# A change to a kernel

A Trainium2 kernel in raw Bass. Each change is traced through the code before it is run; then its result is given, and at the end why.

## The inputs

From the reference program:

~~~python
D_MODEL = 2048
BATCH = 1
SEQ = 256
DEPTH = 1
DEC_BATCH = 8
DEC_SEQ = 8
PAST_LEN = 256
PAGE_SIZE = 128
N_HEADS = 16
HEAD_DIM = D_MODEL // N_HEADS
KV_HEADS = 4
Q_PER_KV = N_HEADS // KV_HEADS
IDX_HEADS = 16
IDX_DIM = 64
TOPK_MAX = 256
Q_BLOCK = 64
N_BUCKETS = 32
MAX_DISTANCE = 128
HG_EXPAND = 128
HG_HEADS = D_MODEL // HG_EXPAND
HG_DK = HG_EXPAND
HG_DV = D_MODEL // HG_HEADS
HG_CHUNK = 32
MEM_LEN = 256
X_HEADS = 4
X_HEAD_DIM = D_MODEL // X_HEADS
D_FF = 11 * D_MODEL // 4
CONV_W = 3
EPS = 1e-6
A_WIDTH = N_HEADS * HEAD_DIM
KV_WIDTH = KV_HEADS * HEAD_DIM
B_WIDTH = HG_HEADS * HG_DV
HG_KWIDTH = HG_HEADS * HG_DK
MERGE_WIDTH = A_WIDTH
MIX_SIZES = (A_WIDTH, KV_WIDTH, KV_WIDTH, IDX_HEADS * IDX_DIM, IDX_HEADS, IDX_DIM,
             HG_KWIDTH, HG_KWIDTH, B_WIDTH, B_WIDTH, MERGE_WIDTH, MERGE_WIDTH)
MIX_WIDTH = sum(MIX_SIZES)
kernel_name = 'hybrid_dsa_hgrn2_memxattn_convffn_step'
~~~

The reference program's inputs, by name, type and shape:

~~~text
x_prompt: float32 [1, 256, 2048]
x_sample: float32 [8, 8, 2048]
mem_prompt: float32 [1, 256, 2048]
cache_k: float32 [1, 20, 128, 4, 128]
cache_v: float32 [1, 20, 128, 4, 128]
cache_idx_k: float32 [1, 20, 128, 64]
cache_mem_k: float32 [1, 8, 256, 4, 512]
cache_mem_v: float32 [1, 8, 256, 4, 512]
state_hgrn: float32 [1, 8, 16, 128, 128]
state_conv: float32 [1, 8, 2, 5632]
page_table: int32 [8, 2]
rel_bias: float32 [32, 16]
hg_lb: float32 [2, 2048]
g_pre_mix: float32 [1, 2048]
w_in: float32 [1, 2048, 16464]
hg_norm: float32 [1, 2048]
w_out: float32 [1, 2048, 2048]
g_post_mix: float32 [1, 2048]
g_pre_x: float32 [1, 2048]
g_mem: float32 [1, 2048]
w_xq: float32 [1, 2048, 2048]
w_xk: float32 [1, 2048, 2048]
w_xv: float32 [1, 2048, 2048]
w_xo: float32 [1, 2048, 2048]
g_post_x: float32 [1, 2048]
g_pre_ffn: float32 [1, 2048]
w_up: float32 [1, 2048, 11264]
conv_w: float32 [1, 3, 5632]
conv_b: float32 [1, 5632]
w_down: float32 [1, 5632, 2048]
g_post_ffn: float32 [1, 2048]
~~~

## The kernel

This version passes the check below. Parts that the changes do not touch are left out, as marked.

~~~python
import math
from contextlib import ExitStack
import numpy as np
import concourse.bass as bass
from concourse import mybir
FP32 = mybir.dt.float32
FP32R = mybir.dt.float32r
I32 = mybir.dt.int32
ALU = mybir.AluOpType
ACT = mybir.ActivationFunctionType
AX = mybir.AxisListType
P = 128
D = 2048
KD = D // P
SEQ = 256
DB, DT = 8, 8
NS = DB * DT
T = SEQ + NS
MEM = 256
PAGE = 128
NPG = 2
PAST = PAGE * NPG
POOL = 20
KVH, QPK, H = 4, 4, 16
IDX = 64
L_S = PAST + DT
TOPK_P, TOPK_S = 64, 66
PAD_S = -TOPK_S % 8
NB, NHG = 32, 16
XH, XD = 4, 4
FF = 5632
FT = FF // P
LV = 7
LVS = 3
R = 4
DOWN_K = FT // R
ARENA = 53184 - R * KD * P - KD * T
EPS = 1e-6
NEG = -1e30
O_Q, O_K, O_V, O_IQ, O_IW, O_IK = 0, 2048, 2560, 3072, 4096, 4112
O_HQ, O_HF, O_HI, O_HG, O_GA, O_GB = 4176, 6224, 8272, 10320, 12368, 14416
DIST0 = PAST + DT - 1
NDIST = 392
PAR_ROWS = (P, 120, 88)
PAR_DMAS = 14
BIAS_DMAS = 1 + 2 * H
HEAD_STEPS = 41
def parameter_rows(A):
    vec = [(0, 16 * i, A[n]) for i, n in enumerate(("g_pre_mix", "hg_norm", "g_post_mix", "g_pre_x", "g_mem",
                                                    "g_post_x", "g_pre_ffn", "g_post_ffn"))]
    vec += [(1, 0, A["hg_lb"][0:1]), (1, 16, A["hg_lb"][1:2]), (1, 32, A["conv_b"]), (1, 76, A["conv_w"][0, 0:1]),
            (2, 0, A["conv_w"][0, 1:2]), (2, 44, A["conv_w"][0, 2:3])]
    return [(g, r, v.rearrange("o (k p) -> (o k) p", p=P)) for g, r, v in vec]
CONST = {}
# ... lines 55 to 60 left out
NCONST = _at
def shape_constants():
    c = np.zeros((P, NCONST), np.float32)
    def put(name, a):
        o, n = CONST[name]
        a = np.asarray(a, np.float32).reshape(a.shape[0], n)
        c[:a.shape[0], o:o + n] = a
# ... lines 68 to 100 left out
    def __init__(self, eng, sem):
        self.eng, self.sem, self.base, self.n = eng, sem, 0, 0
    def did(self, ins):
        ins.then_inc(self.sem, 1)
        self.n += 1
    def sync(self):
        self.eng.wait_ge(self.sem, self.base + self.n)
    def then(self, ins):
        self.did(ins)
        self.sync()
    def enter(self, it, per):
        self.start, self.per = self.base + self.n, per
        self.base, self.n = self.start + it * per, 0
    def leave(self, count):
        assert self.n == self.per, (self.n, self.per)
        self.base, self.n = self.start + count * self.per, 0
def hybrid_layer(nc, A, O, const_dram):
    ctx = ExitStack()
    with ctx:
        def sem(name):
            return ctx.enter_context(nc.semaphore(name))
        ds = bass.ds
        ring_at = -(-nc.sbuf_base // 64) * 64
        ring = ctx.enter_context(nc.sbuf_tensor("ring", [P, R, KD, P], FP32))[:]
        h_at = ring_at + 4 * R * KD * P
        hT = ctx.enter_context(nc.sbuf_tensor("h", [P, KD, T], FP32))[:]
        arena_at = h_at + 4 * KD * T
        arena = ctx.enter_context(nc.sbuf_tensor("arena", [P, ARENA], FP32))
        pages = ctx.enter_context(nc.sbuf_tensor("pages", [1, DB * NPG], I32))
        psum = ctx.enter_context(nc.psum_tensor("psum", [P, 8 * 512], FP32))
        bias_dram = nc.dram_tensor("bias_by_distance", (H, P, NDIST), FP32, kind="Internal").ap()
        top = [0]
        def take(*shape):
            n = int(np.prod(shape))
            a = arena[:, top[0]:top[0] + n]
            top[0] += n
            assert top[0] <= ARENA
            if len(shape) == 2:
                a = a.rearrange("p (a b) -> p a b", a=shape[0])
            elif len(shape) == 3:
                a = a.rearrange("p (a b c) -> p a b c", a=shape[0], b=shape[1])
            return a
        def alias(name, offset, *shape):
            return nc.alloc_sbuf_tensor_at(name, [P] + list(shape), FP32R, offset=offset)[:]
        h_lo = alias("h_low", h_at, KD, T)
        w_lo = alias("w_low", ring_at, R, KD, P)
        SPLIT_AT = ARENA - KD * T - 2 * KD * P
        x_hi = alias("x_high", arena_at + 4 * SPLIT_AT, KD, T)
        w_hi = alias("w_high", arena_at + 4 * (SPLIT_AT + KD * T), 2, KD, P)
        def bank(i, n=1):
            return psum[:, 512 * i:512 * (i + n)]
        consts = take(NCONST)
        def const(name, rows=P):
            o, n = CONST[name]
            return consts[0:rows, o:o + n]
        ident, ones = const("ident"), const("ones")
        level = const("level").rearrange("p (l t) -> p l t", l=8)
        level_s = const("level_s", NS).rearrange("p (l t) -> p l t", l=4)
        causal = const("causal").rearrange("p (a k) -> p a k", a=2)
        par = take(3, P)
        head_par = take(NHG, 3)
        conv_par = take(FT, 4)
        xT = take(KD, T)
        small = take(64)
        sqacc = take(T)
        rstd = take(T)
        var = take(T)
        ntmp = take(T)
        sqbuf = take(2, T)
        BASE = top[0]
        G_PRE_MIX, G_HG, G_POST_MIX, G_PRE_X, G_MEM, G_POST_X, G_PRE_FFN, G_POST_FFN = \
            [par[:, 0, 16 * i:16 * i + 16] for i in range(8)]
        zq_lo = alias("zq_low", arena_at + 4 * top[0], KD, T)
        zq = take(KD, T)
        MIX = top[0]
        kT = take(KVH, T)
        vN = take(3, 512)
        sel_p = take(2, SEQ)
        sel_s = take(T)
        key_out = take(3, 512)
        ik_out = take(3, IDX)
        mT = take(KD, MEM)
        mem_out = take(2, 512)
        C0 = top[0] - 1024
        top[0] = C0
        iqT = take(8, T)
        w_ik = take(KD, 144)
        ikz = take(2, SEQ)
        ikd = take(T)
        iwT = take(T)
# ... lines 191 to 200 left out
        work = take(PAD_S + L_S)
        best = take(8)
        top[0] = C0
        x_rows = take(3, D)
        TA = top[0]
        top[0] = C0 - 1024 - 4096
        top[0] = C0 + 1024
        toep = take(H, SEQ)
        bias_s = take(T)
        qs = take(QPK, SEQ)
        vs = take(2, P)
        bm = take(2, 384)
        prob = take(2, 384)
        probT = take(2, 384)
        smx = take(8, 4)
        ktp = take(KVH, PAST)
        q_b = take(2, H, DT)
        rep_b = take(2, P)
        rel_sb = take(H)
        dist_sb = take(NDIST)
        top[0] = C0 - 4096
        k_page = take(2, NPG, 512)
        v_page = take(2, NPG, 512)
        logit = take(2, 384)
        top[0] = TA
        m_rows = take(2, D)
        junk = hT.rearrange("p a b -> p (a b)")[:, 0:D]
        diag = take(5, P)
        par_rows = zq.rearrange("p a b -> p (a b)")[:, 0:384].rearrange("p (g c) -> p g c", g=3)
        top[0] = MIX
# ... lines 231 to 254 left out
        top[0] = CONST["causal"][0]
# ... lines 256 to 258 left out
        top[0] = BASE
        qx = take(KD, T)
        top[0] = MIX + KD * T
        kx = take(2, 2, D)
        assert top[0] <= SPLIT_AT
        top[0] = CONST["level"][0]
        kxT = take(2, XD, P)
        top[0] = MIX
# ... lines 267 to 273 left out
        top[0] = BASE
        yT = take(FT, T)
        top[0] = BASE + 3 * D
        conv_rows = take(FF)
        assert top[0] <= BASE + FT * T
        top[0] = CONST["level"][0]
# ... lines 280 to 282 left out
        top[0] = BASE + FT * T
# ... lines 284 to 296 left out
        top[0] = BASE
        y_rows = take(3, D)
        S = {n: sem(n) for n in """
# ... lines 300 to 305 left out
            bias_mm bias_evac bias_stored bias_loaded
            q_staged v_staged bm_ready s_mm s_read s_max s_exp s_prob p_T p_evac pv_mm o_evac
            kv_loaded0 kv_loaded1 kt_T kt_evac b_staged
            f_ready logf_ready d_ready e_ready qk_ready a_mm aT_ready ke_T keN_ready s1_mm s1_ready st_mm
            vm_ready o_mm osq_ready ss_mm v_ready r_seed st_ready state_sent head_done pcol_ready
            sold_loaded0 sold_loaded1
            n_sum n_mm n_var n_seed n_t n_x n_sq n_h slab_hi slab_lo in_hi in_lo h_low v_T v_evac y_high y_low
            kx_loaded0 kx_loaded1 kx_T kx_edve kx_eact kx_used sx_evac sx_T sx_max sx_exp sx_prob sx_pT sx_pevac
            px_max px_exp px_prob px_T px_evac vx_mm vx_evac
            conv_loaded conv_T conv_evac ctx_ready c_ready g_ready y_done cn_T cn_evac xo_T xo_edve xo_eact final_sent
            """.split()}
        N = type("Semaphores", (), S)
        slab_ready = [sem(f"slab{j}_ready") for j in range(R)]
# ... lines 319 to 322 left out
        B_IQ, B_K, B_V, B_QQ, B_MEM = 0, 8, 12, 16, 32
        B_HG = 64
        B_OUT = B_HG + 6 * NHG
        B_XQ, B_XO = B_OUT + KD, B_OUT + 2 * KD
        B_UP = B_XO + KD
        B_DOWN = B_UP + 2 * FT
        B_END = B_DOWN + R * KD
        IN_HG, IN_OUT = 0, 4
        IN_XQ = IN_OUT + 4
        IN_XO = IN_XQ + KD
        IN_UP = IN_XO + 4
        FREE = 2
        ATT_S = float(P) ** -0.5
        X_S = float(512) ** -0.5
        TOK = [(0, P), (P, P), (SEQ, NS)]
# ... lines 338 to 345 left out
        new_mk = O["new_mem_k_prompt"][0, 0].rearrange("(m p) h d -> p m (h d)", p=P)
        new_mv = O["new_mem_v_prompt"][0, 0].rearrange("(m p) h d -> p m (h d)", p=P)
# ... lines 348 to 353 left out
        def two_back(it, per, g):
            return it * per + max(g - 1, 0)
# ... lines 356 to 361 left out
            def slab(s, j, src):
                sp.wait_ge(N.slab_used, s - (R - 1))
                sp.dma_start(ring[:, j], src).then_inc(slab_ready[j], 16)
            def stretch(s0, tiles, w, col):
                with sp.Fori(0, tiles // R) as it:
                    for j in range(R):
                        slab(it * R + s0 + j, j, w[:, :, ds(it * (R * P) + col + j * P, P)])
# ... lines 369 to 436 left out
        def _(pe):
            mm, tr = nc.tensor.matmul, nc.tensor.transpose
            def project(s0, tiles, rhs, n=T):
                with pe.Fori(0, tiles // R) as it:
                    for j in range(R):
                        pe.wait_ge(slab_ready[j], it * 16 + 16 * (s0 // R + 1))
                        pe.wait_ge(N.bank_free, it * R + s0 + j + FREE - 1)
                        for k in range(KD):
                            last = mm(bank(j % 2)[:, 0:n], ring[:, j, k, :], rhs[:, k, :], start=k == 0, stop=k == KD - 1)
                        last.then_inc(N.slab_used, 1)
            def three_products(j, n, lo, split, count):
                out = bank(j % 2)[:, 0:T]
                pe.wait_ge(N.slab_hi, n)
                for k in range(KD):
                    mm(out, w_hi[:, j % 2, k, :], x_hi[:, k, :], start=k == 0, stop=False)
                pe.wait_ge(N.slab_lo, n)
                for k in range(KD):
                    mm(out, w_lo[:, j, k, :], x_hi[:, k, :], start=False, stop=False)
                pe.wait_ge(split, count)
                for k in range(KD):
                    last = mm(out, w_hi[:, j % 2, k, :], lo[:, k, :], start=False, stop=k == KD - 1)
                return last
            def project_split(s0, tiles, lo, split, count):
                with pe.Fori(0, tiles // R) as it:
                    for j in range(R):
                        pe.wait_ge(N.bank_free, it * R + s0 + j + FREE - 1)
                        three_products(j, it * R + s0 - B_HG + j + 1, lo, split, count).then_inc(N.slab_used, 1)
            def project_rows(s_ready, j, free, xx, tiles):
                pe.wait_ge(slab_ready[j], s_ready)
                pe.wait_ge(N.bank_free, free)
                for m, (t0, rows) in enumerate(tiles):
                    for k in range(KD):
                        last = mm(bank(j % 2)[0:rows, m * P:(m + 1) * P], xx[:, k, t0:t0 + rows], ring[:, j, k, :],
                                  start=k == 0, stop=k == KD - 1)
                last.then_inc(N.slab_used, 1)
            pe.wait_ge(N.const_loaded, 16)
            pe.wait_ge(N.par_loaded, PAR_DMAS * 16)
# ... lines 474 to 530 left out
            def sample_scores(b):
                if b >= 2:
                    pe.wait_ge(N.sidx_relu, b - 1)
                mm(bank(6 + b % 2)[:, 0:L_S], iq_s[:, b], ik_all[:, b], start=True, stop=True).then_inc(N.sidx_mm, 1)
            def sample_sum(b):
                pe.wait_ge(N.sidx_relu, b + 1)
                mm(bank(2)[0:NS, 0:L_S], w_sel[:, b], relu_s[:, b % 2], start=b == 0, stop=b == DB - 1)\
                    .then_inc(N.sidx_sum, 1)
# ... lines 539 to 547 left out
            for m, (t0, rows) in enumerate(TOK):
                last = tr(bank(6)[0:rows, m * IDX:(m + 1) * IDX], ikd[0:IDX, t0:t0 + rows], ident[0:IDX, 0:IDX])
            last.then_inc(N.out_T, 1)
            project(B_QQ, 16, hT)
            pe.wait_ge(N.rel_loaded, 16)
            mm(bank(7)[0:H, 0:NDIST], rel_sb[0:NB, :], const("dist", NB), start=True, stop=True).then_inc(N.bias_mm, 1)
            with pe.Fori(0, 8) as it:
                for j in range(R):
                    project_rows(it * 16 + 16 * (B_MEM // R + 1), j, it * R + B_MEM + j + FREE - 1, mT, TOK[:2])
            def scores(it, g):
                pe.wait_ge(N.s_read, two_back(it, QPK, g))
                b = bank(2 + g % 2)
                mm(b[:, 0:P], qs[:, g, 0:P], kT[:, ds(it, 1), 0:P].rearrange("p o k -> p (o k)"), start=True, stop=True)
                mm(b[:, P:3 * P], qs[:, g, P:SEQ], kT[:, ds(it, 1), 0:SEQ].rearrange("p o k -> p (o k)"),
                   start=True, stop=True).then_inc(N.s_mm, 1)
            def weigh(it, g):
                pe.wait_ge(N.s_prob, it * QPK + g + 1)
                pe.wait_ge(N.p_evac, two_back(it, QPK, g))
                b = bank(4 + g % 2)
                for i, (src) in enumerate((0, P, 2 * P)):
                    last = tr(b[:, i * P:(i + 1) * P], prob[:, g % 2, src:src + P], ident)
                last.then_inc(N.p_T, 1)
                pe.wait_ge(N.p_evac, it * QPK + g + 1)
                pe.wait_ge(N.o_evac, two_back(it, QPK, g))
                o = bank(6 + g % 2)
                mm(o[:, 0:SEQ], vs[:, 0], probT[:, g % 2, 0:SEQ], start=True, stop=False)
                mm(o[:, P:SEQ], vs[:, 1], probT[:, g % 2, SEQ:384], start=False, stop=True).then_inc(N.pv_mm, 1)
            pe.wait_ge(N.bias_evac, 1)
            with pe.Fori(0, KVH) as it:
# ... lines 577 to 583 left out
            with pe.Fori(0, DB // 2) as it:
                for e in range(2):
# ... lines 586 to 609 left out
                    for i in range(2):
                        tr(bank(5)[:, i * P:(i + 1) * P], prob[:, e, i * P:(i + 1) * P], ident)
                    tr(bank(5)[0:NS, 2 * P:3 * P], prob[:, e, PAST:T], ident).then_inc(N.p_T, 1)
                    pe.wait_ge(N.p_evac, n1 + H)
                    pe.wait_ge(N.o_evac, it * 2 + e + H)
# ... lines 615 to 622 left out
            pe.wait_ge(N.o_evac, H + DB)
            def head(it, e):
                k1 = it * 2 + e + 1
                def tile(g):
                    n = 6 * e + g
                    pe.wait_ge(N.bank_free, it * 12 + B_HG + n + FREE - 1)
                    return n % R, it * 12 + n + 1
                def project_one(g):
                    three_products(*tile(g), h_lo, N.in_lo, 4).then_inc(N.slab_used, 1)
                project_one(0)
                project_one(1)
                project_one(2)
                project_one(3)
                pe.wait_ge(N.head_done, it * 2 + e)
                pe.wait_ge(N.bank_free, it * 12 + B_HG + 6 * e + 3 + FREE)
                for m, (t0, rows) in enumerate(TOK):
                    last = tr(bank(7)[0:rows, m * P:(m + 1) * P], vf[:, t0:t0 + rows], ident)
                last.then_inc(N.v_T, 1)
                project_one(4)
                pe.wait_ge(N.qk_ready, k1)
# ... lines 643 to 682 left out
            def norm_sums(i, pre):
                pe.wait_ge(N.n_sum, i + 1)
                mm(bank(2)[:, 0:T], ones, sqacc, start=True, stop=True).then_inc(N.n_mm, 1)
                if pre:
                    for f in range(KD):
                        pe.wait_ge(N.n_sq, i * KD + f + 1)
                        last = mm(bank(3)[:, 0:T], ones, sqbuf[:, f % 2], start=f == 0, stop=f == KD - 1)
                        last.then_inc(N.n_mm, 1)
# ... lines 691 to 697 left out
            def chunk_T(c, e):
                for dt in range(XD):
                    last = tr(bank(2 + c % 2)[:, dt * P:(dt + 1) * P],
                              kx[:, e, c % 2, (c // 2) * 512 + dt * P:(c // 2) * 512 + (dt + 1) * P], ident)
                last.then_inc(N.kx_T, 1)
            def chunk_evac_wait(half, c):
                pe.wait_ge(N.kx_eact if c % 2 else N.kx_edve, half + c // 2 + 1)
            def sample_chunk(it, e, c):
                chunk_evac_wait((it * 2 + e) * 4, c)
                x, mt = c // 2, c % 2
                for dt in range(XD):
                    last = mm(bank(0)[:, ds(it * 64 + mt * 256 + e * 32 + x * 8, 8)], kxT[:, mt, dt],
                              qx[:, 4 * x + dt, ds(it * 16 + SEQ + e * DT, DT)], start=dt == 0, stop=dt == XD - 1)
                if c == 7:
                    last.then_inc(N.kx_used, 1)
# ... lines 713 to 720 left out
            def prompt_chunk(c):
                chunk_evac_wait(32, c)
                x, mt = c // 2, c % 2
                for qt in range(2):
                    for dt in range(XD):
                        last = mm(bank(4 + 2 * qt + x // 2)[:, (x % 2) * 256 + mt * P:(x % 2) * 256 + (mt + 1) * P],
                                  qx[:, 4 * x + dt, qt * P:(qt + 1) * P], kxT[:, mt, dt], start=dt == 0, stop=dt == XD - 1)
                if c == 7:
                    last.then_inc(N.kx_used, 1)
# ... lines 730 to 783 left out
            last.then_inc(N.conv_T, 1)
            pe.wait_ge(N.in_hi, IN_UP + KD)
            project_split(B_UP, 2 * FT, h_lo, N.h_low, 2 * KD)
            pe.wait_ge(N.y_done, FT)
            with pe.Fori(0, KD // 2) as it:
                for e in range(2):
                    pe.wait_ge(N.bank_free, it * 2 + B_DOWN + e + FREE - 1)
                    pe.wait_ge(slab_ready[0], it * 32 + 16 * (B_DOWN // R + e + 1))
                    for k in range(DOWN_K):
                        last = mm(bank(e)[:, 0:T], ring[:, 0, k, :], yT[:, k, :], start=k == 0, stop=False)
                    last.then_inc(N.slab_used, 1)
                    for j in range(1, R):
                        pe.wait_ge(N.y_low, j)
                        pe.wait_ge(N.slab_lo, it * 6 + B_DOWN - B_HG + 3 * e + j)
                        for k in range(DOWN_K):
                            wh = wd_hi[:, (3 * e + j) % 2, k, :]
                            mm(bank(e)[:, 0:T], wh, y_hi[j][:, k, :], start=False, stop=False)
                            mm(bank(e)[:, 0:T], wh, y_lo[j][:, k, :], start=False, stop=False)
                            last = mm(bank(e)[:, 0:T], w_lo[:, j, k, :], y_hi[j][:, k, :], start=False,
                                      stop=j == R - 1 and k == DOWN_K - 1)
                        last.then_inc(N.slab_used, 1)
            norm_sums(2, False)
            for f in range(FT):
# ... lines 807 to 810 left out
                if c == 3:
                    last.then_inc(N.cn_T, 1)
            pe.wait_ge(N.n_x, 3 * KD)
            i = 0
            for m, (t0, rows) in enumerate(TOK):
# ... lines 816 to 823 left out
        def _(dve):
            V = nc.vector
            st = Steps(dve, N.dve_step)
            def refine(r, v, tmp):
                st.then(V.tensor_tensor(tmp, r, r, ALU.mult))
                st.then(V.tensor_tensor(tmp, tmp, v, ALU.mult))
                st.then(V.tensor_scalar(tmp, tmp, -0.5, 1.5, ALU.mult, ALU.add))
                return V.tensor_tensor(r, r, tmp, ALU.mult)
# ... lines 832 to 893 left out
            def top(w, rounds, rows):
                for _ in range(rounds):
                    st.then(V.max(best[0:rows], w))
                    st.then(V.match_replace(w, best[0:rows], w, -3e38))
            for qt in range(2):
# ... lines 899 to 902 left out
                st.then(V.tensor_scalar(w, w, -2e38, NEG, ALU.is_gt, ALU.mult))
                V.tensor_tensor(sel_p[:, qt, 0:kk], w, causal[:, qt, 0:kk], ALU.add).then_inc(N.selected, 1)
                dve.wait_ge(N.selected, qt + 1)
            dve.wait_ge(N.sidx_sum, DB)
            st.did(V.memset(work[0:NS, 0:PAD_S], 3e38))
# ... lines 908 to 914 left out
            new = w[:, PAST:L_S]
            st.then(V.tensor_tensor(new, new, const("causal_new", NS), ALU.add))
            V.tensor_tensor(sel_s[0:NS, PAST:T].rearrange("p (b t) -> p b t", t=DT),
                            new.rearrange("p (o t) -> p o t", o=1).broadcast_to([NS, DB, DT]),
                            const("other_seq", NS).rearrange("p (b t) -> p b t", t=DT), ALU.add).then_inc(N.selected, 1)
            dve.wait_ge(N.selected, 3)
            dve.wait_ge(N.bias_mm, 1)
            V.tensor_copy(dist_sb[0:H, :], bank(7)[0:H, 0:NDIST]).then_inc(N.bias_evac, 1)
            dve.wait_ge(N.bias_loaded, 16 * BIAS_DMAS)
            def logits(it, g):
                dve.wait_ge(N.s_mm, it * QPK + g + 1)
                dve.wait_ge(N.bm_ready, it * 8 + 2 * g + 2)
                V.scalar_tensor_tensor(logit[:, g % 2], bank(2 + g % 2)[:, 0:384], ATT_S, bm[:, g % 2], ALU.mult, ALU.add)\
                    .then_inc(N.s_read, 1)
                dve.wait_ge(N.s_read, it * QPK + g + 1)
                st.did(V.tensor_reduce(smx[:, g, 0:1], logit[:, g % 2, 0:P], AX.X, ALU.max, negate=True))
                V.tensor_reduce(smx[:, g, 1:2], logit[:, g % 2, P:384], AX.X, ALU.max, negate=True).then_inc(N.s_max, 1)
            def normalise(it, g):
                dve.wait_ge(N.s_exp, it * QPK + g + 1)
                st.then(V.reciprocal(smx[:, 4 + g, 2:4], smx[:, g, 2:4]))
                st.did(V.tensor_scalar(prob[:, g % 2, 0:P], prob[:, g % 2, 0:P], smx[:, 4 + g, 2:3], None, ALU.mult))
                V.tensor_scalar(prob[:, g % 2, P:384], prob[:, g % 2, P:384], smx[:, 4 + g, 3:4], None, ALU.mult)\
                    .then_inc(N.s_prob, 1)
# ... lines 938 to 947 left out
            with dve.Fori(0, DB // 2) as it:
                st.enter(it, 2)
                for e in range(2):
# ... lines 951 to 954 left out
                    dve.wait_ge(N.s_read, n1)
                    V.tensor_reduce(smx[:, e, 0:1], logit[:, e, 0:T], AX.X, ALU.max, negate=True).then_inc(N.s_max, 1)
                    dve.wait_ge(N.s_exp, n1)
                    st.then(V.reciprocal(smx[:, 4 + e, 2:3], smx[:, e, 2:3]))
                    V.tensor_scalar(prob[:, e, 0:T], prob[:, e, 0:T], smx[:, 4 + e, 2:3], None, ALU.mult)\
                        .then_inc(N.s_prob, 1)
            st.leave(DB // 2)
            dve.wait_ge(N.o_evac, H + DB)
            def slab_low(n, j):
                dve.wait_ge(N.slab_hi, n - B_HG + 1)
                V.tensor_tensor(w_lo[:, j], ring[:, j], w_hi[:, j % 2].bitcast(FP32), ALU.subtract).then_inc(N.slab_lo, 1)
            def input_low(src, lo, q0, n0):
                for q in range(4):
                    c = slice(4 * q, 4 * q + 4)
                    dve.wait_ge(N.in_hi, n0 + q + 1)
                    V.tensor_tensor(lo[:, c], src[:, c], x_hi[:, c].bitcast(FP32), ALU.subtract).then_inc(N.in_lo, 1)
            for j in range(2):
                slab_low(B_HG + j, j)
            input_low(hT, h_lo, 0, IN_HG)
            def bcast(a, n):
                return a.rearrange("p (o t) -> p o t", o=1).broadcast_to([P, n, a.shape[1]])
            def head(it, e, last_head=False):
                k1 = it * 2 + e + 1
                s0 = it * 12 + B_HG + 6 * e + FREE
                def low(g):
                    n = 6 * e + g + 2
                    slab_low(it * 12 + B_HG + n, n % R)
# ... lines 982 to 1066 left out
                def four(it):
                    for j in range(R):
                        y = hT[:, ds(it * R + j, 1)].rearrange("p o t -> p (o t)")
                        dve.wait_ge(N.bank_free, it * R + s0 + FREE + j + 1)
                        st.then(V.tensor_tensor(ntmp, y, y, ALU.mult))
                        st.then(V.tensor_tensor(sqacc, sqacc, ntmp, ALU.add))
                        slab_low(it * R + s0 + j + 2, (j + 2) % R)
# ... lines 1074 to 1100 left out
            def evac_even(it, e, n0):
                for c in range(0, 8, 2):
                    cc = n0 + c if it is None else it * 16 + 8 * e + c
                    dve.wait_ge(N.kx_T, cc + 1)
                    V.tensor_copy(kxT[:, 0].rearrange("p a b -> p (a b)"), bank(2)).then_inc(N.kx_edve, 1)
# ... lines 1106 to 1175 left out
            for j in range(1, R):
                dve.wait_ge(N.y_high, j)
                V.tensor_tensor(y_lo[j], yT[:, j * DOWN_K:(j + 1) * DOWN_K], y_hi[j].bitcast(FP32), ALU.subtract)\
                    .then_inc(N.y_low, 1)
                if j == 1:
                    st.then(V.memset(sqacc, 0.0))
            with dve.Fori(0, KD // 2) as it:
                st.enter(it, 4)
                for e in range(2):
                    for j in range(1, R):
                        dve.wait_ge(N.slab_hi, it * 6 + B_DOWN - B_HG + 3 * e + j)
                        V.tensor_tensor(w_lo[:, j, 0:DOWN_K], ring[:, j, 0:DOWN_K], wd_hi[:, (3 * e + j) % 2].bitcast(FP32),
                                        ALU.subtract).then_inc(N.slab_lo, 1)
                    y = hT[:, ds(it * 2 + e, 1)].rearrange("p o t -> p (o t)")
                    dve.wait_ge(N.bank_free, it * 2 + B_DOWN + FREE + e + 1)
                    st.then(V.tensor_tensor(ntmp, y, y, ALU.mult))
                    st.then(V.tensor_tensor(sqacc, sqacc, ntmp, ALU.add))
            st.leave(KD // 2)
            V.memset(rstd[:, 0:1], 0.0).then_inc(N.n_sum, 1)
            post_norm(2, 5, G_POST_FFN, None, 2 * (1 + KD) + 1)
            for i in range(0, 12, 2):
# ... lines 1197 to 1201 left out
        def _(act):
            F = nc.scalar.activation
            st = Steps(act, N.act_step)
            act.dma_start(consts, const_dram).then_inc(N.const_loaded, 16)
            def met():
                act.wait_ge(N.const_loaded, 16)
# ... lines 1208 to 1232 left out
            def evacuate(s0, tiles, dst, n=T):
                with act.Fori(0, tiles // 2) as it:
                    for e in range(2):
                        act.wait_ge(N.slab_used, it * 2 + s0 + e + 1)
                        met()
                        F(dst[:, ds(it * 2 + e, 1), 0:n].rearrange("p o t -> p (o t)"), bank(e)[:, 0:n], ACT.Copy)\
                            .then_inc(N.bank_free, 1)
# ... lines 1240 to 1263 left out
            for m, (_, rows) in enumerate(TOK):
                act.wait_ge(N.out_T, m + 1)
                F(key_out[0:rows, m], bank(3 + m)[0:rows], ACT.Copy).then_inc(N.out_evac, 1)
            act.wait_ge(N.out_T, 4)
            F(ik_out[:, 0:2], bank(6)[:, 0:2 * IDX].rearrange("p (m c) -> p m c", m=2), ACT.Copy).then_inc(N.out_evac, 1)
            F(ik_out[0:NS, 2], bank(6)[0:NS, 2 * IDX:3 * IDX], ACT.Copy).then_inc(N.out_evac, 1)
            evacuate(B_QQ, 16, zq)
            for which, dst in ((0, new_mk), (1, new_mv)):
                with act.Fori(0, 4) as it:
                    act.wait_ge(N.memo_sent, it * 16 + 64 * which)
                    for j in range(R):
                        act.wait_ge(N.slab_used, it * R + B_MEM + 16 * which + j + 1)
                        F(mem_out[:, :, j * P:(j + 1) * P], bank(j % 2)[:, 0:2 * P].rearrange("p (m c) -> p m c", m=2), ACT.Copy)\
                            .then_inc(N.bank_free, 1)
                    act.wait_ge(N.bank_free, it * R + B_MEM + 16 * which + R + FREE)
                    act.dma_start(dst[:, :, ds(it * 512, 512)], mem_out).then_inc(N.memo_sent, 16)
            act.wait_ge(N.memo_sent, 128)
            def exps(it, g):
                act.wait_ge(N.s_max, it * QPK + g + 1)
                act.wait_ge(N.p_T, two_back(it, QPK, g))
                F(prob[:, g % 2, 0:P], logit[:, g % 2, 0:P], ACT.Exp, bias=smx[:, g, 0:1], accum_out=smx[:, g, 2:3])
                F(prob[:, g % 2, P:384], logit[:, g % 2, P:384], ACT.Exp, bias=smx[:, g, 1:2],
                  accum_out=smx[:, g, 3:4]).then_inc(N.s_exp, 1)
            def copies(it, g):
                act.wait_ge(N.p_T, it * QPK + g + 1)
                F(probT[:, g % 2], bank(4 + g % 2)[:, 0:384], ACT.Copy).then_inc(N.p_evac, 1)
                met()
                act.wait_ge(N.pv_mm, it * QPK + g + 1)
                F(zq[:, ds(it * QPK + g, 1), 0:SEQ].rearrange("p o t -> p (o t)"), bank(6 + g % 2)[:, 0:SEQ], ACT.Copy)\
                    .then_inc(N.o_evac, 1)
            act.wait_ge(N.selected, 3)
            with act.Fori(0, KVH) as it:
                act.wait_ge(N.s_mm, it * QPK)
                met()
                F(qs, zq[:, ds(it * QPK, QPK), 0:SEQ], ACT.Copy).then_inc(N.q_staged, 1)
                exps(it, 0)
                for g in range(1, QPK):
# ... lines 1301 to 1303 left out
            with act.Fori(0, DB // 2) as it:
                for e in range(2):
                    n1 = it * 2 + e + 1 + H
                    act.wait_ge(N.pv_mm, it * 2 + e + H)
                    new = ds(it * 16 + SEQ + e * DT, DT)
                    F(q_b[:, e], zq[:, :, new], ACT.Copy).then_inc(N.b_staged, 1)
                    met()
                    F(rep_b[0:NS, e], const("spread", NS)[:, ds(it * 256 + e * P, P)], ACT.Copy).then_inc(N.b_staged, 1)
# ... lines 1312 to 1318 left out
                    act.wait_ge(N.p_T, n1)
                    F(probT[:, e, 0:PAST], bank(5)[:, 0:PAST], ACT.Copy)
                    F(probT[0:NS, e, PAST:384], bank(5)[0:NS, PAST:384], ACT.Copy).then_inc(N.p_evac, 1)
                    met()
                    act.wait_ge(N.pv_mm, n1)
                    F(zq[:, :, new], bank(6)[:, 0:P].rearrange("p (h t) -> p h t", t=DT), ACT.Copy).then_inc(N.o_evac, 1)
            def slab_high(j, ready):
                act.wait_ge(slab_ready[j], ready)
                F(w_hi[:, j % 2], ring[:, j], ACT.Copy).then_inc(N.slab_hi, 1)
            def first_highs(n):
                for j in range(2):
                    slab_high(j, 16 * (n // R + 1))
            def evacuate_split(s0, dst, more=True):
                def four(it, last):
                    for j in range(R):
                        n = s0 + j + 2
                        act.wait_ge(N.slab_used, it * R + s0 + j + 1)
                        met()
                        F(dst[:, ds(it * R + j, 1), 0:T].rearrange("p o t -> p (o t)"), bank(j % 2)[:, 0:T], ACT.Copy)\
                            .then_inc(N.bank_free, 1)
                        if j < 2 or not last:
                            slab_high(n % R, it * 16 + 16 * (n // R + 1))
                with act.Fori(0, KD // R - (0 if more else 1)) as it:
                    four(it, False)
                if not more:
                    four(KD // R - 1, True)
            def input_high(src, heads=0):
                for q in range(4):
                    if heads:
                        act.wait_ge(N.head_done, heads * (q + 1))
                    F(x_hi[:, 4 * q:4 * q + 4], src[:, 4 * q:4 * q + 4], ACT.Copy).then_inc(N.in_hi, 1)
# ... lines 1350 to 1355 left out
                def high(g):
                    n = B_HG + 6 * e + g + 2
                    slab_high(n % R, it * 48 + 16 * (n // R + 1))
                def b(g):
                    return bank((6 * e + g) % 2)
# ... lines 1361 to 1405 left out
            def seed(nv):
                act.wait_ge(N.n_var, nv)
                st.then(F(rstd, var, ACT.Ln))
                F(rstd, rstd, ACT.Exp, scale=-0.5).then_inc(N.n_seed, 1)
            def norm(i, nv, mmv, pre):
                seed(nv)
                if pre:
                    for f in range(KD):
                        act.wait_ge(N.n_x, i * KD + f + 1)
                        if f >= 2:
                            act.wait_ge(N.n_mm, mmv + f - 1)
                        F(sqbuf[:, f % 2], xT[:, f], ACT.Square).then_inc(N.n_sq, 1)
                    seed(nv + 1)
                    for f in range(KD):
                        act.wait_ge(N.n_h, i * KD + f + 1)
                        F(x_hi[:, f], hT[:, f], ACT.Copy).then_inc(N.in_hi, 1)
# ... lines 1422 to 1428 left out
            def evac_odd(it, e, n0):
                for c in range(1, 8, 2):
                    cc = n0 + c if it is None else it * 16 + 8 * e + c
                    act.wait_ge(N.kx_T, cc + 1)
                    F(kxT[:, 1].rearrange("p a b -> p (a b)"), bank(3), ACT.Copy).then_inc(N.kx_eact, 1)
# ... lines 1434 to 1491 left out
            def down_high(it, e, j):
                act.wait_ge(slab_ready[j], it * 32 + 16 * (B_DOWN // R + e + 1))
                act.wait_ge(N.slab_used, it * 8 + B_DOWN + 4 * e + (-1, 0, 2)[j - 1])
                F(wd_hi[:, (3 * e + j) % 2], ring[:, j, 0:DOWN_K], ACT.Copy).then_inc(N.slab_hi, 1)
# ... lines 1496 to 1517 left out
        def _(pool):
            G = nc.gpsimd
# ... lines 1520 to 1542 left out
            def table(offset, ap):
                return bass.AP(tensor=bias_dram.tensor, offset=offset, ap=ap)
            pool.dma_start(toep, table(DIST0 - (SEQ - 1) + P - 1, [[NDIST - 1, P], [P * NDIST, H], [1, SEQ]]))\
                .then_inc(N.bias_loaded, 16)
            for h in range(H):
# ... lines 1548 to 1550 left out
                pool.dma_start(bias_s[rows, PAST:T].rearrange("p (b t) -> p b t", t=DT),
                               table(h * P * NDIST + DIST0, [[NDIST - 1, DT], [0, DB], [1, DT]])).then_inc(N.bias_loaded, 16)
            pool.wait_ge(N.bias_loaded, 16 * BIAS_DMAS)
            def page_loads(pool_it, e, first):
                for pg in range(NPG):
                    at = pool_it * 4 + (2 * e + pg) if not first else 2 * e + pg
                    src = pages[0:1, ds(at, 1)] if not first else pages[0:1, at:at + 1]
                    page = pool.value_load(src, min_val=0, max_val=POOL - 1)
                    for buf, cache in ((k_page, "cache_k"), (v_page, "cache_v")):
                        pool.dma_start(buf[:, e, pg, :], A[cache][0][ds(page, 1)].rearrange("o s h d -> (o s) (h d)"))\
                            .then_inc(kv_loaded[e], 16)
            def bias_and_mask(it):
                for g in range(QPK):
                    pool.wait_ge(N.s_read, two_back(it, QPK, g))
                    hrow = toep[:, ds(it * QPK + g, 1), :].rearrange("p o k -> p (o k)")
                    G.tensor_tensor(bm[:, g % 2, 0:P], hrow[:, P:SEQ], sel_p[:, 0, 0:P], ALU.add).then_inc(N.bm_ready, 1)
                    G.tensor_tensor(bm[:, g % 2, P:384], hrow, sel_p[:, 1, :], ALU.add).then_inc(N.bm_ready, 1)
            bias_and_mask(0)
            pool.wait_ge(N.memo_sent, 128)
            for e in range(2):
                page_loads(0, e, True)
            with pool.Fori(1, KVH) as it:
                bias_and_mask(it)
            with pool.Fori(1, DB // 2) as it:
                for e in range(2):
                    pool.wait_ge(N.pv_mm, it * 2 + e + H - 1)
                    page_loads(it, e, False)
            with pool.Fori(0, NHG // 2) as it:
                for e in range(2):
# ... lines 1580 to 1582 left out
                    G.tensor_copy(pcol, head_par[:, ds(it * 2 + e, 1), :].rearrange("p o c -> p (o c)"))\
                        .then_inc(N.pcol_ready, 1)
                    pool.wait_ge(N.v_evac, k1)
                    G.tensor_tensor(v_m[0:NS], vh[0:NS, 2].rearrange("p (o v) -> p o v", o=1).broadcast_to([NS, DB, P]),
                                    const("seq_of", NS).rearrange("p (b o) -> p b o", o=1).broadcast_to([NS, DB, P]),
# ... lines 1588 to 1592 left out
            def h_low(n0):
                for f in range(KD):
                    pool.wait_ge(N.in_hi, n0 + f + 1)
                    G.tensor_tensor(h_lo[:, f], hT[:, f], x_hi[:, f].bitcast(FP32), ALU.subtract).then_inc(N.h_low, 1)
            def add_residual(i):
                for f in range(KD):
                    pool.wait_ge(N.n_t, i * KD + f + 1)
                    G.tensor_tensor(xT[:, f], xT[:, f], hT[:, f], ALU.add).then_inc(N.n_x, 1)
# ... lines 1601 to 1616 left out
OUT_SHAPES = {
# ... lines 1618 to 1624 left out
def kernel(**inputs):
# ... lines 1626 to 1629 left out
    for name, a in list(inputs.items()) + [("shape_constants", shape_constants())]:
        a = np.ascontiguousarray(a)
        arrays["in_" + name] = a
        A[name] = nc.dram_tensor("in_" + name, a.shape, mybir.dt.from_np(a.dtype), kind="ExternalInput").ap()
    O = {n: nc.dram_tensor("out_" + n, s, FP32, kind="ExternalOutput").ap() for n, s in OUT_SHAPES.items()}
# ... lines 1635 to 1638 left out
~~~

## The check

Each version is built for the chip and then run in the instruction-level simulator with its race detector on. The run must end, and the outputs must be finite and agree with the reference within bounds. A version can fail by a data race, a semaphore race, a deadlock, NaN or inf, wrong values, a read of memory that it has not written, or a refusal by the build. The simulator fills memory that was never written with NaN and refuses most reads of bytes that still belong to an earlier tile.

## Change 1, to the kernel above

~~~diff
--- before.py
+++ after.py
@@ -162,6 +162,7 @@
         conv_par = take(FT, 4)
         xT = take(KD, T)
         small = take(64)
+        mf = arena[:, top[0]:top[0] + 2 * MEM].rearrange("p (a b) -> p a b", a=2)
         sqacc = take(T)
         rstd = take(T)
         var = take(T)
@@ -179,9 +180,10 @@
         sel_s = take(T)
         key_out = take(3, 512)
         ik_out = take(3, IDX)
+        m_lo = alias("m_low", arena_at + 4 * top[0], KD, MEM)
         mT = take(KD, MEM)
-        mem_out = take(2, 512)
-        C0 = top[0] - 1024
+        mem_out = key_out[:, 0:2]
+        C0 = top[0]
         top[0] = C0
         iqT = take(8, T)
         w_ik = take(KD, 144)
@@ -204,9 +206,14 @@
         x_rows = take(3, D)
         TA = top[0]
         top[0] = C0 - 1024 - 4096
-        top[0] = C0 + 1024
+        top[0] = C0
         toep = take(H, SEQ)
         bias_s = take(T)
+        rel_sb = take(H)
+        dist_sb = take(NDIST)
+        M_HI = SPLIT_AT + KD * (T - MEM)
+        m_hi = alias("m_high", arena_at + 4 * M_HI, KD, MEM)
+        assert top[0] <= M_HI
         qs = take(QPK, SEQ)
         vs = take(2, P)
         bm = take(2, 384)
@@ -216,12 +223,10 @@
         ktp = take(KVH, PAST)
         q_b = take(2, H, DT)
         rep_b = take(2, P)
-        rel_sb = take(H)
-        dist_sb = take(NDIST)
+        logit = take(2, 384)
         top[0] = C0 - 4096
         k_page = take(2, NPG, 512)
         v_page = take(2, NPG, 512)
-        logit = take(2, 384)
         top[0] = TA
         m_rows = take(2, D)
         junk = hT.rearrange("p a b -> p (a b)")[:, 0:D]
@@ -309,7 +314,7 @@
             f_ready logf_ready d_ready e_ready qk_ready a_mm aT_ready ke_T keN_ready s1_mm s1_ready st_mm
             vm_ready o_mm osq_ready ss_mm v_ready r_seed st_ready state_sent head_done pcol_ready
             sold_loaded0 sold_loaded1
-            n_sum n_mm n_var n_seed n_t n_x n_sq n_h slab_hi slab_lo in_hi in_lo h_low v_T v_evac y_high y_low
+            n_sum n_mm n_var n_seed n_t n_x n_sq n_h slab_hi slab_lo in_hi in_lo h_low v_T v_evac m_high m_low mem_T mem_copied y_high y_low
             kx_loaded0 kx_loaded1 kx_T kx_edve kx_eact kx_used sx_evac sx_T sx_max sx_exp sx_prob sx_pT sx_pevac
             px_max px_exp px_prob px_T px_evac vx_mm vx_evac
             conv_loaded conv_T conv_evac ctx_ready c_ready g_ready y_done cn_T cn_evac xo_T xo_edve xo_eact final_sent
@@ -460,7 +465,7 @@
                 with pe.Fori(0, tiles // R) as it:
                     for j in range(R):
                         pe.wait_ge(N.bank_free, it * R + s0 + j + FREE - 1)
-                        three_products(j, it * R + s0 - B_HG + j + 1, lo, split, count).then_inc(N.slab_used, 1)
+                        three_products(j, it * R + s0 - B_MEM + j + 1, lo, split, count).then_inc(N.slab_used, 1)
             def project_rows(s_ready, j, free, xx, tiles):
                 pe.wait_ge(slab_ready[j], s_ready)
                 pe.wait_ge(N.bank_free, free)
@@ -551,9 +556,34 @@
             project(B_QQ, 16, hT)
             pe.wait_ge(N.rel_loaded, 16)
             mm(bank(7)[0:H, 0:NDIST], rel_sb[0:NB, :], const("dist", NB), start=True, stop=True).then_inc(N.bias_mm, 1)
-            with pe.Fori(0, 8) as it:
-                for j in range(R):
-                    project_rows(it * 16 + 16 * (B_MEM // R + 1), j, it * R + B_MEM + j + FREE - 1, mT, TOK[:2])
+            def memory_tile(it, i):
+                n, j, out = it * R + i, i % R, bank(i % 2)[:, 0:MEM]
+                pe.wait_ge(N.bank_free, it * R + i + B_MEM + FREE - 1)
+                pe.wait_ge(N.slab_hi, n + 1)
+                for k in range(KD):
+                    mm(out, w_hi[:, j % 2, k, :], m_hi[:, k, :], start=k == 0, stop=False)
+                pe.wait_ge(N.slab_lo, n + 1)
+                for k in range(KD):
+                    mm(out, w_lo[:, j, k, :], m_hi[:, k, :], start=False, stop=False)
+                for k in range(KD):
+                    last = mm(out, w_hi[:, j % 2, k, :], m_lo[:, k, :], start=False, stop=k == KD - 1)
+                last.then_inc(N.slab_used, 1)
+            def memory_T(it, i):
+                pe.wait_ge(N.bank_free, it * R + i + B_MEM + FREE + 1)
+                pe.wait_ge(N.mem_copied, it * R + max(i - 1, 0))
+                for m in range(2):
+                    last = tr(bank(2 + i % 2)[:, m * P:(m + 1) * P], mf[:, i % 2, m * P:(m + 1) * P], ident)
+                last.then_inc(N.mem_T, 1)
+            pe.wait_ge(N.m_low, 4)
+            memory_tile(0, 0)
+            with pe.Fori(0, 7) as it:
+                for i in range(R):
+                    memory_tile(it, i + 1)
+                    memory_T(it, i)
+            for i in range(R):
+                if i < R - 1:
+                    memory_tile(7, i + 1)
+                memory_T(7, i)
             def scores(it, g):
                 pe.wait_ge(N.s_read, two_back(it, QPK, g))
                 b = bank(2 + g % 2)
@@ -626,7 +656,7 @@
                 def tile(g):
                     n = 6 * e + g
                     pe.wait_ge(N.bank_free, it * 12 + B_HG + n + FREE - 1)
-                    return n % R, it * 12 + n + 1
+                    return n % R, it * 12 + B_HG - B_MEM + n + 1
                 def project_one(g):
                     three_products(*tile(g), h_lo, N.in_lo, 4).then_inc(N.slab_used, 1)
                 project_one(0)
@@ -794,7 +824,7 @@
                     last.then_inc(N.slab_used, 1)
                     for j in range(1, R):
                         pe.wait_ge(N.y_low, j)
-                        pe.wait_ge(N.slab_lo, it * 6 + B_DOWN - B_HG + 3 * e + j)
+                        pe.wait_ge(N.slab_lo, it * 6 + B_DOWN - B_MEM + 3 * e + j)
                         for k in range(DOWN_K):
                             wh = wd_hi[:, (3 * e + j) % 2, k, :]
                             mm(bank(e)[:, 0:T], wh, y_hi[j][:, k, :], start=False, stop=False)
@@ -918,8 +948,19 @@
                             new.rearrange("p (o t) -> p o t", o=1).broadcast_to([NS, DB, DT]),
                             const("other_seq", NS).rearrange("p (b t) -> p b t", t=DT), ALU.add).then_inc(N.selected, 1)
             dve.wait_ge(N.selected, 3)
+            def slab_low(n, j):
+                dve.wait_ge(N.slab_hi, n - B_MEM + 1)
+                V.tensor_tensor(w_lo[:, j], ring[:, j], w_hi[:, j % 2].bitcast(FP32), ALU.subtract).then_inc(N.slab_lo, 1)
+            for q in range(4):
+                c = slice(4 * q, 4 * q + 4)
+                dve.wait_ge(N.m_high, q + 1)
+                V.tensor_tensor(m_lo[:, c], mT[:, c], m_hi[:, c].bitcast(FP32), ALU.subtract).then_inc(N.m_low, 1)
             dve.wait_ge(N.bias_mm, 1)
             V.tensor_copy(dist_sb[0:H, :], bank(7)[0:H, 0:NDIST]).then_inc(N.bias_evac, 1)
+            with dve.Fori(0, 8) as it:
+                for j in range(R):
+                    slab_low(it * R + B_MEM + j, j)
+            dve.wait_ge(N.slab_used, B_HG)
             dve.wait_ge(N.bias_loaded, 16 * BIAS_DMAS)
             def logits(it, g):
                 dve.wait_ge(N.s_mm, it * QPK + g + 1)
@@ -960,9 +1001,6 @@
                         .then_inc(N.s_prob, 1)
             st.leave(DB // 2)
             dve.wait_ge(N.o_evac, H + DB)
-            def slab_low(n, j):
-                dve.wait_ge(N.slab_hi, n - B_HG + 1)
-                V.tensor_tensor(w_lo[:, j], ring[:, j], w_hi[:, j % 2].bitcast(FP32), ALU.subtract).then_inc(N.slab_lo, 1)
             def input_low(src, lo, q0, n0):
                 for q in range(4):
                     c = slice(4 * q, 4 * q + 4)
@@ -1183,7 +1221,7 @@
                 st.enter(it, 4)
                 for e in range(2):
                     for j in range(1, R):
-                        dve.wait_ge(N.slab_hi, it * 6 + B_DOWN - B_HG + 3 * e + j)
+                        dve.wait_ge(N.slab_hi, it * 6 + B_DOWN - B_MEM + 3 * e + j)
                         V.tensor_tensor(w_lo[:, j, 0:DOWN_K], ring[:, j, 0:DOWN_K], wd_hi[:, (3 * e + j) % 2].bitcast(FP32),
                                         ALU.subtract).then_inc(N.slab_lo, 1)
                     y = hT[:, ds(it * 2 + e, 1)].rearrange("p o t -> p (o t)")
@@ -1267,16 +1305,47 @@
             act.wait_ge(N.out_T, 4)
             F(ik_out[:, 0:2], bank(6)[:, 0:2 * IDX].rearrange("p (m c) -> p m c", m=2), ACT.Copy).then_inc(N.out_evac, 1)
             F(ik_out[0:NS, 2], bank(6)[0:NS, 2 * IDX:3 * IDX], ACT.Copy).then_inc(N.out_evac, 1)
-            evacuate(B_QQ, 16, zq)
-            for which, dst in ((0, new_mk), (1, new_mv)):
-                with act.Fori(0, 4) as it:
-                    act.wait_ge(N.memo_sent, it * 16 + 64 * which)
-                    for j in range(R):
-                        act.wait_ge(N.slab_used, it * R + B_MEM + 16 * which + j + 1)
-                        F(mem_out[:, :, j * P:(j + 1) * P], bank(j % 2)[:, 0:2 * P].rearrange("p (m c) -> p m c", m=2), ACT.Copy)\
-                            .then_inc(N.bank_free, 1)
-                    act.wait_ge(N.bank_free, it * R + B_MEM + 16 * which + R + FREE)
-                    act.dma_start(dst[:, :, ds(it * 512, 512)], mem_out).then_inc(N.memo_sent, 16)
+            def slab_high(j, ready):
+                act.wait_ge(slab_ready[j], ready)
+                F(w_hi[:, j % 2], ring[:, j], ACT.Copy).then_inc(N.slab_hi, 1)
+            def first_highs(n):
+                for j in range(2):
+                    slab_high(j, 16 * (n // R + 1))
+            evacuate(B_QQ, 8, zq[:, 0:8])
+            act.wait_ge(N.selected, 3)
+            for q in range(4):
+                F(m_hi[:, 4 * q:4 * q + 4], mT[:, 4 * q:4 * q + 4], ACT.Copy).then_inc(N.m_high, 1)
+            evacuate(B_QQ + 8, 8, zq[:, 8:16])
+            first_highs(B_MEM)
+            def memory_evac(it, i, more=True):
+                act.wait_ge(N.slab_used, it * R + i + B_MEM + 1)
+                F(mf[:, i % 2], bank(i % 2)[:, 0:MEM], ACT.Copy).then_inc(N.bank_free, 1)
+                if more:
+                    slab_high((i + 2) % R, it * 16 + 16 * ((B_MEM + i + 2) // R + 1))
+            def memory_rows(it, i):
+                act.wait_ge(N.mem_T, it * R + i + 1)
+                F(mem_out[:, :, i * P:(i + 1) * P], bank(2 + i % 2)[:, 0:2 * P].rearrange("p (m c) -> p m c", m=2), ACT.Copy)\
+                    .then_inc(N.mem_copied, 1)
+            def send(it, dst, col):
+                act.wait_ge(N.mem_copied, it * R + R)
+                act.dma_start(dst[:, :, ds(col, 512)], mem_out).then_inc(N.memo_sent, 16)
+            memory_evac(0, 0)
+            act.wait_ge(N.out_sent, 96)
+            for first, end, dst in ((0, 4, new_mk), (4, 7, new_mv)):
+                with act.Fori(first, end) as it:
+                    for i in range(R):
+                        memory_evac(it, i + 1)
+                        if i == 0:
+                            act.wait_ge(N.memo_sent, it * 16)
+                        memory_rows(it, i)
+                    send(it, dst, it * 512 - first * 512)
+            for i in range(R):
+                if i < R - 1:
+                    memory_evac(7, i + 1, more=i == 0)
+                if i == 0:
+                    act.wait_ge(N.memo_sent, 7 * 16)
+                memory_rows(7, i)
+            send(7, new_mv, 3 * 512)
             act.wait_ge(N.memo_sent, 128)
             def exps(it, g):
                 act.wait_ge(N.s_max, it * QPK + g + 1)
@@ -1322,12 +1391,6 @@
                     met()
                     act.wait_ge(N.pv_mm, n1)
                     F(zq[:, :, new], bank(6)[:, 0:P].rearrange("p (h t) -> p h t", t=DT), ACT.Copy).then_inc(N.o_evac, 1)
-            def slab_high(j, ready):
-                act.wait_ge(slab_ready[j], ready)
-                F(w_hi[:, j % 2], ring[:, j], ACT.Copy).then_inc(N.slab_hi, 1)
-            def first_highs(n):
-                for j in range(2):
-                    slab_high(j, 16 * (n // R + 1))
             def evacuate_split(s0, dst, more=True):
                 def four(it, last):
                     for j in range(R):
@@ -1565,8 +1628,8 @@
                     hrow = toep[:, ds(it * QPK + g, 1), :].rearrange("p o k -> p (o k)")
                     G.tensor_tensor(bm[:, g % 2, 0:P], hrow[:, P:SEQ], sel_p[:, 0, 0:P], ALU.add).then_inc(N.bm_ready, 1)
                     G.tensor_tensor(bm[:, g % 2, P:384], hrow, sel_p[:, 1, :], ALU.add).then_inc(N.bm_ready, 1)
+            pool.wait_ge(N.memo_sent, 128)
             bias_and_mask(0)
-            pool.wait_ge(N.memo_sent, 128)
             for e in range(2):
                 page_loads(0, e, True)
             with pool.Fori(1, KVH) as it:
~~~

### Trace

1. Hunks in order.
- `mf` is laid over the next 512 columns at `sqacc`, without taking space.
- `m_lo` is an FP32R alias of `mT`. `mem_out` becomes `key_out[:, 0:2]`. `C0` becomes the top after `mT`.
- `toep`, `bias_s`, `rel_sb`, `dist_sb` start at `C0`. `m_hi` sits at `M_HI`, with an assert. `logit` moves.
- Four semaphores are added: `m_high m_low mem_T mem_copied`.
- PE: slab counts are rebased from B_HG to B_MEM; `memory_tile` and `memory_T` replace `project_rows`.
- DVE: `m_lo` and 32 `slab_low` calls are added before attention.
- ACT: splits, evacuations, row copies and sends are rewritten.
- Pool: the `memo_sent` wait moves ahead of `bias_and_mask(0)`.

2. Sizes. T = 320. ARENA = 53184 − 8192 − 5120 = 39872. SPLIT_AT = 39872 − 5120 − 4096 = 30656. M_HI = 30656 + 16·64 = 31680, and `m_hi` holds 16·256 = 4096 columns, ending at 35776 = SPLIT_AT + KD·T. That is exactly where `w_hi` begins, so `m_hi` and `w_hi` do not overlap. `mf` needs 512 columns; `sqacc` and `rstd` supply 640, so it stays inside them.

3. Old C0 was after `mT` plus `mem_out` (1024) minus 1024, which is after `mT`. New C0 is the same number. Old `toep` began at C0 + 1024, after `mem_out`; now it begins at C0. `k_page` at C0 − 4096 covers `mT`: 2·2·512 = 2048, and `v_page` another 2048, ending at C0. `logit` formerly followed at C0..C0+768, in the old `mem_out` space; it now lies after `rep_b`. Pages are loaded after `memo_sent` ≥ 128, when `m_lo` reads have finished.

4. Does the assert pass? `toep` is 16·256 = 4096, `bias_s` 320, `rel_sb` 16, `dist_sb` 392, in all 4824, so C0 ≤ 26856 is needed. Known pieces before C0: par 384, head_par 48, conv_par 176, xT 5120, small 64, five T blocks and sqbuf (4·320 + 640 = 1920), zq 5120, kT 1280, vN 1536, sel_p 512, sel_s 320, key_out 1536, ik_out 192, mT 4096. The sum is 22304, plus NCONST. NCONST is in left-out lines. Known constants such as ident, ones (256), level 8·128, causal 512, spread 1024 and dist 392 make it several thousand; the bound is 4552. The exact total cannot be formed. The later pieces, qs 1024, vs 256, bm 768, prob 768, probT 768, smx 32, ktp 1024, q_b 256, rep_b 256, logit 768, total 5920 and end at C0 + 10744, which must be ≤ 39872; that is easy. The old end was C0 + 1024 + 4824 + 5152 = C0 + 11000, so growth is negative.

5. `m_hi` overlaps the attention staging from `qs` on and part of the index workspace (`ikz`, `ikd`, and others). Who still reads those when ACT writes `m_hi`? `act.wait_ge(N.selected, 3)` precedes it, and selection is the last use of scores by DVE. `ikd` was read by the `out_T` transpose, whose fourth increment ACT already waited on. `x_rows` is older still. PE's reads of relu and index values precede `sidx_sum`, before `selected`. These are closed.

6. Is `rel_sb` written while the index workspace is live? Its load is in left-out Pool or SP lines, and formerly its address was C0 + 1024 + 4096 + 320 + 5152 = C0 + 10592; now it is C0 + 4416. The index workspace from C0 holds iqT 2560, w_ik 2304 (C0+2560..4864), then ikz, ikd and so on. So `rel_sb` at C0+4416..4432 lies inside `w_ik`. Which wait guards the load? The line is not shown. `dist_sb` is written by DVE after `selected` 3, `m_low` work and `bias_mm`; that is safe against `w_ik`, consumed long before. `x_rows` covers C0..C0+6144 too, and old `rel_sb` at +10592 sat outside it. The load's position decides, and it is left out, so no fault is claimed.

7. `m_hi` against staging: `qs` begins C0 + 4824 and attention's first write of it by ACT follows the `memo_sent` 128 wait. `bm` is written by Pool in `bias_and_mask(0)`, and the wait now precedes it. `memo_sent` 128 implies every memory tile's PE reads are done. `vs` staging on SP or another engine is in left-out lines; the shown `q_staged v_staged` pairs sit in ACT's loop or in an unseen engine. `ktp` follows page loads. `toep` and `bias_s` are loaded by Pool below M_HI, guarded by `bias_evac` in left-out lines, and the assert covers their separation.

8. PE counts. B_MEM = 32, `n` = it·4 + i. Tile 0 waits `bank_free` ≥ 32 + 1 = 33; FREE is 2, so 34 after Q's 32 tiles: one buffer's slack per bank. Tile 1 waits 34, meaning Q tile 31 evacuated from bank 1. `evacuate` split in two gives 16 increments as before, and `s0` for the second is B_QQ + 8 = 24: `slab_used` waits 25..32. Closed.

9. ACT/PE order. `memory_evac(0,0)` waits `slab_used` 33, copies bank 0, frees, then `slab_high(2, it*16+16*((34)//4+1))` = 144, the ninth load of slot 2. For i = 4 (from `memory_evac(it,3+1)`): slot (6)%4 = 2, count 16·((38)//4+1) = 160: right. `bank(i % 2)` for i = 4 is bank 0. `w_hi[j%2]` is overwritten for tile n+2 after `slab_used` of n. `w_hi` for tile 31 is made at evac of 29, i.e. `memory_evac(7,1)`, with `more=i==0`: right. Total highs 32.

10. `first_highs(32)` follows both evacuations; `slab_ready` 144 on slots 0 and 1. SP loads tile s after `slab_used` ≥ s − 3, so tile 33 needs 30: available. DVE's `slab_low` waits `slab_hi` n + 1, 1 to 32. Writing `w_lo` over `ring[:, j]` in place: ACT has read that slot, and the new load waits on `slab_used`. The first HG highs give `slab_hi` 33, and PE's tile offset B_HG − B_MEM + n + 1 = 33: matches. `project_split` and DOWN use −B_MEM alike.

11. Deadlock around DVE: `m_low` needs `m_high`, which ACT issues after `evacuate(B_QQ, 8)`. PE's `bias_mm` follows its project, needing `bank_free` 33 at most for later tiles; ACT's second evacuation waits for DVE's `selected` 3, which DVE raises before it waits for `m_high` and `bias_mm`. Past its wait for `bias_mm`, DVE `slab_low` does not depend on PE except through ACT. PE tile waits `m_low` 4. No cycle there.

12. `memory_T(0,0)`: `bank_free` ≥ 32 + 2 + 1 = 35 means evac of tile 0 done. It comes after tile 1 on PE. mf[0] is rewritten by evac of tile 2, for which ACT waits `slab_used` of tile 2, issued on PE after `memory_T(0,0)`; TensorE's page states MATMULs complete in program order, so the transpose has read. Banks 2/3: `mem_copied` ≥ max(i−1,0): at i = 2 needs 1, copy of tile 0; at it = 1, i = 0 needs 4 where 3 suffices. Is 4 reachable? ACT copies tile 3 after `memory_evac(0,4)`, needing PE tile 4, issued before `memory_T(1,0)`, and `mem_T` 4 also. Closed. Bank 3's prior user was key transposes, evacuated before.

13. `mf` over `sqacc`/`rstd`: the pre-mix and memory norms end before projections; the later norm writes after. `mem_out` over `key_out` waits `out_sent` 96: key, value and index row sends; whether 96 is the total is unseen. `vN` is separate.

14. Sends: `memo_sent` ≥ it·16 guards reuse of `mem_out`, and column is it·512 − first·512: 4..6 give 0..1024, then 1536 for 7. `dve.wait_ge(N.slab_used, B_HG)` = 64 is reached. The trailing rows of `m_lo` and `mT` are element-aligned subtracts, in place.

15. `bias_and_mask(0)` now waits memory sends, but what ACT's sends wait for from Pool, such as `out_sent` 96, Pool issues before that wait. FP32R matmuls have both operands FP32R and 256 moving columns. The riskiest access is `m_hi` over index space, closed by `act.wait_ge(N.selected, 3)` with the `out_T` wait before it; the unseen `rel_sb` load and NCONST remain. The forecast is a pass.

Verdict before the run: it passes the check (chance of passing: 66 in 100).

### Result

The version passed the check.

## Why change 1 passed

A near version failed with a data race:

~~~text
RaceCondition: Single-core race (core 0)
WRITE(arena) without proper synchronization with prior op READ(m_high_55) which is PE instruction #2388, but this WRITE is only synchronized with PE instructions through #2366.
Prior Instruction I-1822 :  PE Matmult out=[dt.float32@psum_set:[[4096, 128], [1, 256]]] in=[dt.float32r@m_high_55_set+768:[[4096, 128], [1, 256]], dt.float32r@w_low_50_set+4480:[[8192, 128], [1, 128]]] start_tensor_calc=False stop_tensor_calc=False tile_size=(128, 128) tile_position=(0, 0) 
[cut]
~~~

From that version to this one:

~~~diff
--- before.py
+++ after.py
@@ -961,4 +961,5 @@
                 for j in range(R):
                     slab_low(it * R + B_MEM + j, j)
+            dve.wait_ge(N.slab_used, B_HG)
             dve.wait_ge(N.bias_loaded, 16 * BIAS_DMAS)
             def logits(it, g):
~~~

The riskiest reuse is at the end of the memory stretch: `m_hi` lies over columns that attention later stages into. Every `memory_tile` reads `m_hi`, so any engine that next writes there must first know that PE has finished tile 31.

ACT and Pool get this from `memo_sent` 128, which follows the last transposes. DVE gets it from `dve.wait_ge(N.slab_used, B_HG)`, because each tile's last matmul raises `slab_used` and 64 means all 32 memory tiles are done. The Trainium skill's TensorE page says matmuls start and end in order.

The near version lacks only that line. Its last `slab_low` waits for `slab_hi` 32, which ACT raises after evacuating tile 29, so DVE knows PE only through tile 29. The message fits: `w_low` at +4480 with `m_high` at +768 is slot 2, k = 3, the low-weight pass of tile 30. After #2366 come two transposes, then 16 + 4 matmuls, which gives #2388. The write is not named; likely it is a DVE write in the left-out attention lines before `logits`, such as staging `vs`. The deciding rule, that a write over another name's bytes must be ordered after their last reader, here by a wait, comes from the message and the code.

On a chip. No chip run of this version is shown, and a pass in the simulator leaves that open.

The trace in hindsight. The forecast was right, but no step gave the deciding reason. Step 7 left `vs` staging to "left-out lines", and step 14 noted only that `dve.wait_ge(N.slab_used, B_HG)` "is reached", not that it keeps DVE off `m_hi`. Step 15 closed `m_hi` with `selected`, which together with the `out_T` wait of step 5 covers its first write but not its later reuse.

Step 4: "five T blocks" is false; the code takes four before `sqbuf`, as the step's own 4·320 has it. Step 8: "after Q's 32 tiles" is false; `project(B_QQ, 16, hT)` has 16, and 32 is the running total. Step 11: its project "needing `bank_free` 33 at most" is one too high; the last Q tile waits for 32, and memory tile 0 waits for 33.

Steps 4, 6, 7 and 13 rested partly on left-out lines. The pass settles, for the build and simulator, the `M_HI` assert, the `rel_sb` load and `out_sent` 96.

To carry over. When a change lays a matmul operand over space that a later phase reuses, check for each engine writing there that a wait covers the operand's last matmul; a wait met through an earlier tile's evacuation, as `slab_hi` is here, stops short of the last tiles.
